# A change to a kernel

A Trainium2 kernel in raw Bass. Each change is traced through the code before it is run; then its result is given, and at the end why.

## The inputs

From the reference program:

~~~python
D_MODEL = 1024
BATCH = 1
SEQ = 256
DEPTH = 1
DEC_BATCH = 1
DEC_SEQ = 1024
PAST_LEN = 128
D_MIX = D_MODEL
CONV_W = D_MIX // 2
CONV_K = 3
N_HEADS = 4
V_DIM = (D_MIX // 2) // N_HEADS
QK_DIM = V_DIM // 2
QK_W = N_HEADS * QK_DIM
V_W = N_HEADS * V_DIM
N_GATES = 4
CHUNK = 128
N_EXPERTS = 16
EXPERT_FF = 1024
CAPACITY_FACTOR = 2
EPS = 1e-6
SPLITS = (CONV_W, 2 * CONV_W, 3 * CONV_W,
          3 * CONV_W + QK_W, 3 * CONV_W + 2 * QK_W,
          3 * CONV_W + 2 * QK_W + V_W, 3 * CONV_W + 2 * QK_W + 2 * V_W)
D_IN = 3 * CONV_W + 2 * QK_W + 2 * V_W + N_GATES * N_HEADS
kernel_name = "hybrid_conv_mlstm_ec_moe_encoder"
_drawn_inputs = setup_inputs
def setup_inputs(seed: int = 0) -> dict:
    key = jax.random.key(seed)
    ks = jax.random.split(key, 16)
    f32 = jnp.float32
    x_prompt = jax.random.normal(ks[0], (BATCH, SEQ, D_MODEL), f32)
    x_sample = jax.random.normal(ks[1], (DEC_BATCH, DEC_SEQ, D_MODEL), f32)
    norm1_g = 1.0 + 0.05 * jax.random.normal(ks[2], (DEPTH, D_MODEL), f32)
    w_in = jax.random.normal(ks[3], (DEPTH, D_MODEL, D_IN), f32) * D_MODEL ** -0.5
    conv_w = jax.random.normal(ks[4], (DEPTH, CONV_K, CONV_W), f32) * CONV_K ** -0.5
    i_bias = 0.1 * jax.random.normal(ks[5], (DEPTH, 2, N_HEADS), f32)
    f_bias = jnp.linspace(3.0, 6.0, N_HEADS, dtype=f32)[None, None, :] + \
        0.1 * jax.random.normal(ks[6], (DEPTH, 2, N_HEADS), f32)
    gate_bias = jnp.stack([i_bias[:, 0], f_bias[:, 0], i_bias[:, 1], f_bias[:, 1]], axis=1)
    head_norm_g = 1.0 + 0.05 * jax.random.normal(ks[7], (DEPTH, V_W), f32)
    w_out = jax.random.normal(ks[8], (DEPTH, D_MIX, D_MODEL), f32) * D_MIX ** -0.5
    norm2_g = 1.0 + 0.05 * jax.random.normal(ks[9], (DEPTH, D_MODEL), f32)
    w_router = jax.random.normal(ks[10], (DEPTH, D_MODEL, N_EXPERTS), f32) * D_MODEL ** -0.5
    w_gate = jax.random.normal(ks[11], (DEPTH, N_EXPERTS, D_MODEL, EXPERT_FF), f32) * D_MODEL ** -0.5
    w_up = jax.random.normal(ks[12], (DEPTH, N_EXPERTS, D_MODEL, EXPERT_FF), f32) * D_MODEL ** -0.5
    w_down = jax.random.normal(ks[13], (DEPTH, N_EXPERTS, EXPERT_FF, D_MODEL), f32) * EXPERT_FF ** -0.5
    final_g = 1.0 + 0.05 * jax.random.normal(ks[14], (D_MODEL,), f32)
    return {"x_prompt": x_prompt, "x_sample": x_sample, "norm1_g": norm1_g, "w_in": w_in,
            "conv_w": conv_w, "gate_bias": gate_bias, "head_norm_g": head_norm_g, "w_out": w_out,
            "norm2_g": norm2_g, "w_router": w_router, "w_gate": w_gate, "w_up": w_up,
            "w_down": w_down, "final_g": final_g}
def setup_inputs(seed=0):
    import zlib
    import numpy as np
    out = dict(_drawn_inputs(seed))
    spreads = {}
    factors = {'head_norm_g': 2.889, 'norm2_g': 3.206}
    for name, (base, spread) in spreads.items():
        noise = np.random.default_rng([zlib.crc32(name.encode()), seed]).standard_normal(out[name].shape)
        drawn = base * np.exp(spread * noise) if base else spread * noise
        out[name] = __import__('jax').numpy.asarray(drawn.astype(out[name].dtype))
    for name, factor in factors.items():
        out[name] = (out[name] * factor).astype(out[name].dtype)
    return out
~~~

## The kernel

This version passes the check below. Parts that the changes do not touch are left out, as marked.

~~~python
from contextlib import ExitStack
import concourse.bass as bass
from concourse import mybir
ALU = mybir.AluOpType
ACT = mybir.ActivationFunctionType
AX_X = mybir.AxisListType.X
F32 = mybir.dt.float32
F32R = mybir.dt.float32r
BF16 = mybir.dt.bfloat16
U32 = mybir.dt.uint32
P = 128
NEG = -1.0e30
# ... lines 13 to 19 left out
def hybrid_conv_mlstm_moe(nc, x_prompt, x_sample, norm1_g, w_in, conv_w, gate_bias, head_norm_g, w_out,
                          norm2_g, w_router, w_gate, w_up, w_down, final_g, y_prompt, y_sample):
    D = x_prompt.shape[2]
    SP_, SS_ = x_prompt.shape[1], x_sample.shape[1]
    T = SP_ + SS_
    KD = D // P
    NT = T // P
    NTP = SP_ // P
    CW = conv_w.shape[2]
    H = gate_bias.shape[2]
    DV = (D // 2) // H
    DK = DV // 2
    QK = H * DK
    VW = H * DV
    NE = w_gate.shape[1]
# ... lines 35 to 41 left out
    GATE_ROWS = 100
    ROWS = 36
# ... lines 44 to 48 left out
    qk_d = nc.dram_tensor("qk_d", (4, P, T), F32).ap()
    v_d = nc.dram_tensor("v_d", (T, VW), F32).ap()
    o_d = nc.dram_tensor("o_d", (T, VW), F32).ap()
# ... lines 52 to 58 left out
    groups = [(0, SP_)] + [(SP_ + i * 512, 512) for i in range(SS_ // 512)]
    BATCHES = [(0, 2), (2, 6), (6, NT)]
# ... lines 61 to 63 left out
    c_gates = c_o + VW
    CH = 256
    chunks = [("k", c_k, 0), ("q", c_q, 0)] + [("v", c_v + i * CH, i) for i in range(VW // CH)] + \
             [("o", c_o + i * CH, i) for i in range(VW // CH)]
# ... lines 68 to 78 stand in the diff
    for g in pgroups:
        if g[1] in EV_DVE:
            n_dve += 1
            ev_at.append(("dve", n_dve))
        else:
            n_act += 1
            ev_at.append(("act", n_act))
    NST = 4
    staged = [i for i, g in enumerate(pgroups) if g[1] in ("k", "q", "v", "o", "gb")]
    stage_no = {i: s for s, i in enumerate(staged)}
# ... lines 89 to 94 stand in the diff
        def sem(name):
            return out.enter_context(nc.semaphore(name))
        def keep(name, shape, dt=F32):
            return out.enter_context(nc.sbuf_tensor(name, shape, dt))
        psum = out.enter_context(nc.psum_tensor("psum", [P, 8, 512], F32))
        ident = keep("ident", [P, P])
        colS = keep("colS", [P, 36, 40])
# ... lines 102 to 118 stand in the diff
                for n, shape, dt in specs:
                    got[n] = s.enter_context(nc.sbuf_tensor(n, shape, dt))
                for part in inner:
                    with ExitStack() as t:
                        for n, shape, dt in part:
                            got[n] = t.enter_context(nc.sbuf_tensor(n, shape, dt))
            return got
        b = stage_buffers([
            ("hn_hi", [P, KD, T], F32R), ("hn_lo", [P, KD, T], F32R),
# ... lines 128 to 141 stand in the diff
            ("kTs", [P, 2, 2, P], F32), ("qz", [P, 2, H, P], F32), ("vs", [P, 2, H, VPAD], F32),
            ("og", [P, 2, VW], F32), ("negm", [P, 2, 2 * H, P], F32), ("inter", [P, 2, 4, P], F32),
            ("sts", [P, 2, 2, 2, VPAD], F32), ("cvs", [P, 2, CW // P, P], F32),
            ("X", [P, 2 * H, P], F32), ("E", [P, 2 * H, P], F32), ("SD", [P, 2 * H, P], F32),
            ("qs", [P, 2 * H, P], F32), ("hb", [P, H, DV], F32), ("ht", [P, H, DV], F32), ("junkh", [P, H, DV], F32),
            ("mix", [P, H, DV], F32), ("mxh", [P, 2, KD, P], F32R), ("mxl", [P, 2, KD, P], F32R),
# ... lines 148 to 151 left out
        RAW, RING = 8, 6
        PIECE = KD * CH
        f = stage_buffers([
            ("eraw", [P, RAW, PIECE], F32), ("ehi", [P, RING, PIECE], F32R), ("elo", [P, RING, PIECE], BF16),
            ("xg", [P, D], F32), ("xgp", [P, CH], F32),
            ("xc", [P, 2, KD, 2, NC], F32R), ("xb", [P, 2, KD, NC], BF16),
            ("gu", [P, 2, 2, 2, NC], F32), ("sg", [P, 2, NC], F32), ("hid", [P, KF, NC], F32),
            ("hc", [P, KF, 2, CAPS], F32R), ("hbf", [P, KF, CAPS], BF16),
            ("yt", [P, D], F32), ("yp", [P, CH], F32),
            ("idx", [P, 2, 2], U32), ("gcol", [P, 2], F32)])
        z = stage_buffers([("fx", [P, NT, D], F32), ("fq", [P, D], F32), ("gf", [P, D], F32),
# ... lines 163 to 169 stand in the diff
            "ld0 ld1 ld_mix0 ld_mix1 ld_x0 ld_x1 padded masked qs_done s_ps x_done e_done sd_done num_ps "
            "den_done hb_done ht_done hsum og_done mix_done mixT_ps mxh_done mxl_done o_ps x1_done "
# ... lines 172 to 176 left out
        x_in = (S["x_in0"], S["x_in1"], S["x_in2"])
        w_ind, stg = (S["w_in0"], S["w_in1"]), (S["st0"], S["st1"], S["st2"], S["st3"])
# ... lines 179 to 187 left out
        def rows_of(row):
            return row.partition_broadcast(P).rearrange("p a n -> p (a n)")
        seqs = [(0, NTP), (NTP, NT)]
# ... lines 191 to 193 left out
        def natural(ap2, lo, hi):
            return ap2[:, lo * P:hi * P]
        def reverse(ap2, lo, hi):
            return ap2[:, hi * P - 1:lo * P - 1:-1] if lo else ap2[:, hi * P - 1::-1]
# ... lines 198 to 216 left out
        def token_psum(bank, g):
            if g < 2:
                return psum[:, bank, :].rearrange("p (k t) -> p k t", k=4)
            return psum[:, bank, 0:CH].rearrange("p (c j t) -> p c j t", c=2, j=4)
# ... lines 221 to 242 stand in the diff
                    sp.wait_ge(S["rows_out"], 16 * 6)
                    for q in range(NST):
                        sp.wait_ge(stg[q], 16 * len([g for g in after_v if stage_no[g] % NST == q]))
                    with nc.allow_non_contiguous_dma(reason="decays by head"):
# ... lines 247 to 261 left out
            step_after = [5, 5] + [pgroups[g][0] + 1 for g in STATE_AT[:NT - 2]]
            for j in range(NCH + 1):
# ... lines 264 to 275 stand in the diff
                if n >= 2:
                    sp.wait_ge(S["num_ps"], n - 1)
# ... lines 278 to 303 left out
            sp.dma_start(d["hgb"][:, :], rows_of(head_norm_g)).then_inc(S["cst_in"], 16)
            sp.dma_start(d["g2b"][:, :], rows_of(norm2_g)).then_inc(S["cst_in"], 16)
# ... lines 306 to 312 left out
            sp.wait_ge(S["wo_lo"], KD)
# ... lines 314 to 345 left out
            sp.dma_start(z["gf"][:, :], rows_of(final_g.rearrange("(a d) -> a d", a=1))).then_inc(S["gf_in"], 16)
# ... lines 347 to 353 left out
        def _(pool):
            ch = Chain(pool, S["pool_ch"])
            ch(pool.memset(ident[:, :], 0.0))
            pool.affine_select(out=ident[:, :], in_=ident[:, :], compare_op=ALU.not_equal, fill=1.0, base=0,
                               pattern=[[-1, P]], channel_multiplier=1).then_inc(S["const"], 1)
            pool.memset(b["gbias"][:, :], 0.0).then_inc(S["zeroed"], 1)
# ... lines 360 to 370 stand in the diff
            pool.memset(b["LI"][:, :], 0.0).then_inc(S["zeroed"], 1)
            def store_group(i):
                _, kind, part, m, t0, w = pgroups[i]
                s = stage_no[i] % NST
                who, n = ev_at[i]
                pool.wait_ge(S["ev_act"] if who == "act" else S["ev_dve"], n)
                if kind in ("k", "q"):
                    dst = qk_d[(2 if kind == "k" else 0) + m, :, t0:t0 + w]
                elif kind in ("v", "o"):
                    dst = (v_d if kind == "v" else o_d)[m * P:(m + 1) * P, part * CH:(part + 1) * CH]
# ... lines 381 to 387 stand in the diff
                        for dr in range(2):
                            rows, dst = slice(32 * dr, 32 * dr + H), slice(4 * dr, 4 * dr + 4)
                            pool.dma_start(negm_d[dst, :], b["R"][rows, 4, :]).then_inc(S["rows_out"], 16)
                            pool.dma_start(inter_d[dst, :], b["R"][rows, 3, :]).then_inc(S["rows_out"], 16)
                            last = (P - 1, 0)[dr]
                            pool.dma_start(decay_d[dst, :], b["R"][rows, 3, last::P][:, 0:NT]
                                           ).then_inc(S["rows_out"], 16)
# ... lines 395 to 405 left out
            for s in range(NST):
                pool.wait_ge(stg[s], 16 * len([i for i in staged if stage_no[i] % NST == s]))
# ... lines 408 to 495 left out
        @block.scalar
        def _(act):
# ... lines 498 to 577 stand in the diff
                        act.activation(colS[:, 12 * k:12 * k + n, 0:ROWS],
                                       psum[:, k, 0:480].rearrange("p (a c) -> p a c", c=40)[:, 0:n, 0:ROWS], ACT.Copy
                                       ).then_inc(S["col_done"], 1)
            barrier(act, 1)
            def exponentials(n):
# ... lines 583 to 585 left out
                act.activation(d["E"][:, :, :], d["X"][:, :, :], ACT.Exp).then_inc(S["e_done"], 1)
            def out_high(h):
                act.wait_ge(wo_in[h], 16)
                for k in range(4 * h, 4 * h + 4):
                    act.activation(d["woh"][:, k, :], d["woraw"][:, k, :], ACT.Copy).then_inc(S["wo_hi"], 1)
            exponentials(0)
            out_high(0)
            for n in range(NT + 2):
# ... lines 594 to 617 left out
                if n >= 2:
# ... lines 619 to 621 left out
                    act.activation(d["tkT"][:, :, :], psum[:, 1:3, :].rearrange("p a (k t) -> p (a k) t", k=4),
                                   ACT.Copy).then_inc(S["tkT_done"], 1)
# ... lines 624 to 635 left out
                if n < NT:
                    act.wait_ge(S["mixT_ps"], n + 1)
                    act.activation(d["mxh"][:, n % 2, 4:8, :], psum[:, 5, :].rearrange("p (k t) -> p k t", k=4),
                                   ACT.Copy).then_inc(S["mxh_done"], 1)
# ... lines 640 to 654 left out
            def tokens_high(e, s, g, bank):
                act.wait_ge(S["exT_ps"], 3 * e + g + 1)
                act.activation(token_slots(f["xc"][:, s, :, 0, :], g), token_psum(bank, g), ACT.Copy
                               ).then_inc(S["xc_hi"], 1)
            def y_out(e, last=False):
                act.wait_ge(S["dn_ps"], 4 * e + 4)
                act.wait_ge(S["idx_cp"], 1 + 3 * e + (2 if last else 3))
                for h in range(2):
                    act.activation(f["yt"][:, 512 * h:512 * h + 512], psum[:, 4 + h, :], ACT.Copy,
                                   scale=f["gcol"][:, 0:1])
# ... lines 665 to 715 left out
        def _(dve):
            ch = Chain(dve, S["dve_ch"])
            def inverse_root(r, v, t):
                ch(dve.tensor_scalar(v, v, EPS, None, ALU.add))
                ch(dve.tensor_scalar(r.bitcast(U32), v.bitcast(U32), -0.5, float(0x5f3759df), ALU.mult, ALU.add))
                c = 1.0
                for _ in range(3):
                    ch(dve.tensor_tensor(t, r, r, ALU.mult))
                    ch(dve.tensor_tensor(t, t, v, ALU.mult))
                    ch(dve.scalar_tensor_tensor(r, t, -3.0 * c * c, r, ALU.add, ALU.mult))
                    c = -2.0 * c ** 3
# ... lines 727 to 758 stand in the diff
                return t2[0:ROWS, :].rearrange("r (c t) -> r c t", t=P)
            def gate_rows():
                dve.wait_ge(S["zeroed"], 6)
                dve.wait_ge(S["soft"], 1)
                r = slice(64, GATE_ROWS)
                ch(dve.scalar_tensor_tensor(b["GA"][r, :], b["GA"][r, :], 0.0, b["TM"][r, :], ALU.min, ALU.subtract))
                dve.tensor_copy(b["LF"][0:H, :], b["GA"][64:64 + H, :])
                dve.tensor_copy(b["LI"][0:H, :], b["GA"][0:H, :])
                for lo, hi in seqs:
                    dve.tensor_copy(natural(b["LF"][32:32 + H, :], lo, hi), reverse(b["GA"][96:96 + H, :], lo, hi))
                    i = dve.tensor_copy(natural(b["LI"][32:32 + H, :], lo, hi),
                                        reverse(b["GA"][32:32 + H, :], lo, hi))
                ch(i)
                zero = zrow[:, 0:1].to_broadcast([ROWS, P])
                for c in range(NT):
                    t = slice(c * P, (c + 1) * P)
# ... lines 775 to 780 stand in the diff
                        ch(dve.memset(b["mst"][:, c:c + 1], 0.0))
                    else:
                        ch(dve.tensor_tensor(b["mst"][:, c:c + 1], last_col(b["MM"], c - 1),
                                             last_col(b["LF"], c - 1), ALU.add))
                    ch(dve.tensor_tensor_scan(b["MM"][:, t], b["LI"][:, t], zero, b["mst"][:, c:c + 1],
                                              ALU.max, ALU.add))
                ends = by_chunk(b["MM"])[:, :, P - 1:P].to_broadcast([ROWS, NT, P])
                dve.tensor_tensor(by_chunk(b["GA"]), by_chunk(b["LI"]), ends, ALU.subtract).then_inc(S["rows_t"], 1)
                dve.tensor_copy(b["R"][0:H, 0, :], b["LI"][0:H, :])
                dve.tensor_scalar(b["R"][0:H, 4, :], b["MM"][0:H, :], -1.0, None, ALU.mult)
                for lo, hi in seqs:
                    dve.tensor_copy(reverse(b["R"][32:32 + H, 0, :], lo, hi), natural(b["LI"][32:32 + H, :], lo, hi))
                    i = dve.tensor_scalar(reverse(b["R"][32:32 + H, 4, :], lo, hi),
                                          natural(b["MM"][32:32 + H, :], lo, hi), -1.0, None, ALU.mult)
                i.then_inc(S["rows_nat"], 1)
                dve.wait_ge(S["rows_nat"], 1)
                dve.tensor_tensor(by_chunk(b["LI"]), b["mst"][:, :].rearrange("r (c a) -> r c a", a=1)
                                  .to_broadcast([ROWS, NT, P]), by_chunk(b["MM"]), ALU.subtract
                                  ).then_inc(S["rows_t"], 1)
                dve.tensor_tensor(b["LF"][:, :], b["LF"][:, :], b["MM"][:, :], ALU.add).then_inc(S["rows_t"], 1)
# ... lines 801 to 814 left out
            def update_states(i):
                dve.wait_ge(S["u_ps"], i + 1)
                if i + 1 < NT:
                    if i >= 1:
                        dve.wait_ge(st_out[(i - 1) % 2], 32 * ((i - 1) // 2 + 1))
                    for dr, c in ((0, fwd[i]), (1, bwd[i])):
                        for pr in range(2):
# ... lines 822 to 824 left out
                            else:
                                k = dve.scalar_tensor_tensor(new, b["ST"][:, i % 2, dr, pr, 0:VA],
                                                             b["dcb"][:, dr, pr, c:c + 1],
                                                             psum[:, 1 + dr, VPAD * pr:VPAD * pr + VA],
# ... lines 829 to 844 stand in the diff
                        for col in (0, SP_ + 1, SP_ + 2, T + 3):
                            i = dve.memset(b["CU"][:, m, col:col + 1], 0.0)
                    ch(i)
                for i in of_chunk[j]:
                    if i in STATE_AT:
                        update_states(STATE_AT.index(i))
                    if i in KEYS_AT:
                        weigh_keys(KEYS_AT.index(i))
                    _, kind, part, m, t0, w = pgroups[i]
# ... lines 854 to 860 stand in the diff
                        dve.tensor_tensor(b["CU"][:, m, t0 + off:t0 + off + w], src, b["gcS"][:, m, t0:t0 + w], ALU.mult
                                          ).then_inc(S["ev_dve"], 1)
                        if i == of_chunk[j][-1]:
                            dve.wait_ge(S["ev_dve"], ev_at[i][1])
                            for mm in range(2):
                                for s0, n, o in ((0, SP_, 0), (SP_, SS_, 2)):
# ... lines 867 to 872 left out
                    else:
                        s = stage_no[i]
                        if s >= NST:
                            dve.wait_ge(stg[s % NST], 16 * (s // NST))
                        dve.tensor_tensor(b["stage"][:, s % NST, 0:w], src, b["CV"][:, m, t0:t0 + w], ALU.mult
                                          ).then_inc(S["ev_dve"], 1)
# ... lines 879 to 920 left out
            def out_low(h):
                for k in range(4 * h, 4 * h + 4):
                    dve.wait_ge(S["wo_hi"], k + 1)
                    dve.tensor_tensor(d["wol"][:, k, :], d["woraw"][:, k, :], d["woh"][:, k, :].bitcast(F32),
                                      ALU.subtract).then_inc(S["wo_lo"], 1)
# ... lines 926 to 929 left out
            for n in range(NT + 2):
# ... lines 931 to 988 left out
                if n < NT:
                    dve.wait_ge(S["mxh_done"], 2 * n + 2)
                    dve.tensor_tensor(d["mxl"][:, s, 4:8, :], psum[:, 5, :].rearrange("p (k t) -> p k t", k=4),
                                      d["mxh"][:, s, 4:8, :].bitcast(F32), ALU.subtract).then_inc(S["mxl_done"], 1)
                if 1 <= n <= NT:
# ... lines 994 to 1002 left out
                    dve.scalar_tensor_tensor(d["tk"][:, q, :], d["x1"][:, q, :], d["mt"][:, q, 1, :], d["g2b"][:, :],
                                             ALU.mult, ALU.mult).then_inc(S["tk_done"], 1)
# ... lines 1005 to 1035 left out
            dve.tensor_copy(IDX[:, :, :], by_expert(psum[:, 5, 0:2 * PROMPT])).then_inc(S["sel_done"], 1)
            dve.wait_ge(S["selT_ps"], 2)
            dve.tensor_copy(GC[:, :, :], by_expert(psum[:, 4, 0:2 * PROMPT])).then_inc(S["sel_done"], 1)
            def low(e, s, j):
                dve.wait_ge(S["ehi"], NB * e + j + 1)
                dve.tensor_tensor(f["elo"][:, j % RING, :], f["eraw"][:, raw_slot(s, j), :],
                                  f["ehi"][:, j % RING, :].bitcast(F32), ALU.subtract).then_inc(S["elo"], 1)
            def tokens_low(e, s, g, bank):
                dve.wait_ge(S["xc_hi"], 3 * e + g + 1)
                dve.tensor_tensor(token_slots(f["xc"][:, s, :, 1, :], g), token_psum(bank, g),
                                  token_slots(f["xc"][:, s, :, 0, :], g).bitcast(F32), ALU.subtract
                                  ).then_inc(S["xc_lo"], 1)
# ... lines 1048 to 1096 left out
            for n in range(NT):
# ... lines 1098 to 1101 left out
                dve.scalar_tensor_tensor(z["fx"][:, n, :], z["fx"][:, n, :], z["fs"][:, 1, n:n + 1], z["gf"][:, :],
                                         ALU.mult, ALU.mult).then_inc(S["f_y"], 1)
        @block.tensor
        def _(pe):
# ... lines 1106 to 1115 stand in the diff
                pe.wait_ge(l1[i % 2], 16 * 4 * (i // 2 + 1))
                if i == 0:
                    pe.wait_ge(S["col_done"], 3)
# ... lines 1119 to 1125 left out
            def chunk_sums(i):
# ... lines 1127 to 1129 left out
                for dr in range(2):
                    for pr in range(2):
                        for half in range(2):
                            h = 2 * pr + half
# ... lines 1134 to 1141 stand in the diff
                if i in KEYS_AT:
                    transpose_keys(KEYS_AT.index(i))
# ... lines 1144 to 1152 stand in the diff
                if i >= 4:
                    who, c = ev_at[i - 4]
                    pe.wait_ge(S["ev_act"] if who == "act" else S["ev_dve"], c)
                for k in range(KD):
                    if kind in ("v", "o"):
                        t = slice(m * P, (m + 1) * P)
# ... lines 1159 to 1180 stand in the diff
                        for q in range(3):
                            a = colslot(c, q)
                            tr = pe.transpose(psum[:, a // 12, (a % 12) * 40:(a % 12) * 40 + ROWS],
                                              b["R"][:, q, c * P:(c + 1) * P], ident[0:ROWS, 0:ROWS])
                            if a % 12 == 11 or a == 3 * NT - 1:
                                tr.then_inc(S["colT_ps"], 1)
# ... lines 1187 to 1272 left out
            pe.transpose(psum[:, 5, 0:SEL], GIF[:, :], ident[0:SEL, 0:SEL]).then_inc(S["selT_ps"], 1)
            pe.transpose(psum[:, 4, 0:SEL], GV[:, :], ident[0:SEL, 0:SEL]).then_inc(S["selT_ps"], 1)
# ... lines 1275 to 1283 left out
            def products(o, j, c, x, xb):
                hi = gate_up_tiles(f["ehi"][:, j % RING, :])
                lo = gate_up_tiles(f["elo"][:, j % RING, :])
# ... lines 1287 to 1358 left out
~~~

## The check

Each version is built for the chip and then run in the instruction-level simulator with its race detector on. The run must end, and the outputs must be finite and agree with the reference within bounds. A version can fail by a data race, a semaphore race, a deadlock, NaN or inf, wrong values, a read of memory that it has not written, or a refusal by the build. The simulator fills memory that was never written with NaN and refuses most reads of bytes that still belong to an earlier tile.

## Change 1, to the kernel above

~~~diff
--- before.py
+++ after.py
@@ -68,11 +68,14 @@
     for i in range(CW // CH):
         chunks += [("gc", c_gc + i * CH, i), ("u", c_u + i * CH, i), ("gb", c_gb + i * CH, i)]
     NCH = len(chunks)
-    pgroups = [(-1, "gate", 0, 0, t0, w) for t0, w in groups]
+    pgroups = []
+    for t0, w in groups:
+        pgroups += [(-1, "gate", 0, 0, t0, w)]
+        pgroups += [(j, chunks[j][0], 0, m, t0, w) for j in range(2) for m in range(2)]
     for j, (kind, _, part) in enumerate(chunks):
         if kind in ("v", "o"):
             pgroups += [(j, kind, part, t, 0, CH) for t in range(NT)]
-        else:
+        elif j >= 2:
             pgroups += [(j, kind, part, m, t0, w) for m in range(2) for t0, w in groups]
     EV_DVE = ("u", "gb")
     ev_at, n_act, n_dve = [], 0, 0
@@ -89,6 +92,7 @@
     of_chunk = {j: [i for i, g in enumerate(pgroups) if g[0] == j] for j in range(-1, NCH)}
     KEYS_AT = [of_chunk[5][0] + 4 * i for i in range(NT)]
     STATE_AT = [g + 3 for g in KEYS_AT]
+    EXPS_AT = [of_chunk[2][3], of_chunk[2][5], of_chunk[2][7]]
     after_v = [i for i in staged if pgroups[i][1] in ("k", "q", "v")]
     out = ExitStack()
     with out:
@@ -102,17 +106,6 @@
         zrow = keep("zrow", [ROWS, 1])
         aff = keep("aff", [P, NT, NE])
         logit_max = keep("logit_max", [P, NT, 4])
-        HALF2, PROMPT = 32, 64
-        SEL = PROMPT + NE
-        AFF = keep("AFF", [SEL, SS_ // 2])
-        GV = keep("GV", [SEL, P])
-        GI = keep("GI", [SEL, P], U32)
-        GIF = keep("GIF", [SEL, P])
-        GV2 = keep("GV2", [NE, P])
-        GI2 = keep("GI2", [NE, P])
-        from_first = keep("from_first", [NE, P])
-        GC = keep("GC", [P, NE, 2])
-        IDX = keep("IDX", [P, NE, 2], U32)
         def stage_buffers(specs, *inner):
             got = {}
             with ExitStack() as s:
@@ -128,14 +121,25 @@
             ("wraw", [P, 2, KD, CH], F32), ("whi", [P, 2, KD, CH], F32R), ("wlo", [P, 2, KD, CH], F32R),
             ("stage", [P, NST, 512], F32),
             ("graw", [P, KD, 4 * H], F32), ("gbias", [P, 1], F32), ("cw", [P, 3, CW // P], F32),
-            ("wg_hi", [P, KD, P], F32R), ("wg_lo", [P, KD, P], F32R), ("mst", [ROWS, NT], F32),
+            ("GA", [P, T], F32), ("g1c", [P, KD], F32), ("wg_hi", [P, KD, P], F32R), ("wg_lo", [P, KD, P], F32R), ("mst", [ROWS, NT], F32),
             ("st1", [P, 3, NT], F32)],
-            [("xa", [P, NT, D], F32), ("g1", [P, D], F32), ("sq1", [P, D], F32)],
-            [("R", [ROWS, 5, T], F32), ("GA", [P, T], F32), ("LI", [ROWS, T], F32), ("LF", [ROWS, T], F32),
+            [("xa", [P, NT, D], F32), ("sq1", [P, D], F32)],
+            [("R", [ROWS, 5, T], F32), ("LI", [ROWS, T], F32), ("LF", [ROWS, T], F32),
              ("MM", [ROWS, T], F32), ("TM", [P, T], F32)],
             [("gcS", [P, 2, T], F32), ("CU", [P, 2, T + 4], F32), ("CV", [P, 2, T], F32),
              ("kT1", [P, 2, 2, 2, P], F32), ("v1", [P, 2, 2, H, VPAD], F32), ("wk", [P, 2, H, DK], F32),
              ("ST", [P, 2, 2, 2, VPAD], F32), ("dcb", [P, 2, 2, NT], F32)])
+        HALF2, PROMPT = 32, 64
+        SEL = PROMPT + NE
+        AFF = keep("AFF", [SEL, SS_ // 2])
+        GV = keep("GV", [SEL, P])
+        GI = keep("GI", [SEL, P], U32)
+        GIF = keep("GIF", [SEL, P])
+        GV2 = keep("GV2", [NE, P])
+        GI2 = keep("GI2", [NE, P])
+        from_first = keep("from_first", [NE, P])
+        GC = keep("GC", [P, NE, 2])
+        IDX = keep("IDX", [P, NE, 2], U32)
         d = stage_buffers([
             ("woh", [P, KD, D], F32R), ("wol", [P, KD, D], F32R),
             ("masks", [P, 2, P], F32), ("hgb", [P, VW], F32), ("g2b", [P, D], F32), ("wr", [P, KD, NE], F32),
@@ -163,7 +167,7 @@
                            ("fs", [P, 4, NT], F32)])
         S = {n: sem("s_" + n) for n in (
             "bar act_ch dve_ch pool_ch "
-            "x_in0 x_in1 x_in2 g1_in xg_done const zeroed small_in sumsq xn_done xT_ps hn_hi hn_lo "
+            "x_in0 x_in1 x_in2 g1_in g1_small const zeroed small_in sumsq xn_done xT_ps hn_hi hn_lo "
             "w_in0 w_in1 wg_hi wg_lo w_hi w_lo proj ev_act ev_dve st0 st1 st2 st3 "
             "soft rows_t rows_exp rows_nat rows_out colT_ps "
             "cst_in dcb_in col_done wo_in0 wo_in1 wo_hi wo_lo l1_0 l1_1 kT_ps wk_done u_ps st_upd st_out0 st_out1 "
@@ -221,22 +225,33 @@
         block = out.enter_context(nc.Block())
         @block.sync
         def _(sp):
-            for i, (lo, hi) in enumerate(BATCHES):
+            def load_tokens(i):
+                lo, hi = BATCHES[i]
                 for n in range(lo, hi):
                     sp.dma_start(b["xa"][:, n, :], x_chunk[n]).then_inc(x_in[i], 16)
-                if i == 0:
-                    sp.dma_start(b["g1"][:, :], rows_of(norm1_g)).then_inc(S["g1_in"], 16)
-                if i == 1:
-                    sp.wait_ge(S["zeroed"], 1)
-                    with nc.allow_non_contiguous_dma(reason="gate columns, biases and taps"):
-                        sp.dma_start(b["graw"][:, :, :], w_in[0, :, c_gates:c_gates + 4 * H]
-                                     .rearrange("(k p) n -> p k n", p=P)).then_inc(S["small_in"], 16)
-                        for row, g in ((0, 0), (32, 2), (64, 1), (96, 3)):
-                            sp.dma_start(b["gbias"][row:row + H, 0:1], gate_bias[0, g, :]
-                                         .rearrange("(h a) -> h a", a=1)).then_inc(S["small_in"], 16)
-                        for k in range(3):
-                            sp.dma_start(b["cw"][:, k, :], conv_w[0, k, :].rearrange("(c p) -> p c", p=P)
-                                         ).then_inc(S["small_in"], 16)
+            def load_chunk(j):
+                if j >= 2:
+                    sp.wait_ge(S["w_lo"], j - 1)
+                col = chunks[j][1]
+                sp.dma_start(b["wraw"][:, j % 2, :, :], w_in[0, :, col:col + CH]
+                             .rearrange("(k p) n -> p k n", p=P)).then_inc(w_ind[j % 2], 16)
+            load_tokens(0)
+            sp.wait_ge(S["zeroed"], 1)
+            with nc.allow_non_contiguous_dma(reason="gate columns, gains, biases and taps"):
+                sp.dma_start(b["g1c"][:, :], norm1_g[0].rearrange("(k p) -> p k", p=P)).then_inc(S["g1_in"], 16)
+                sp.dma_start(b["graw"][:, :, :], w_in[0, :, c_gates:c_gates + 4 * H]
+                             .rearrange("(k p) n -> p k n", p=P)).then_inc(S["g1_in"], 16)
+            load_chunk(0)
+            load_tokens(1)
+            load_chunk(1)
+            with nc.allow_non_contiguous_dma(reason="biases and taps"):
+                for row, g in ((0, 0), (32, 2), (64, 1), (96, 3)):
+                    sp.dma_start(b["gbias"][row:row + H, 0:1], gate_bias[0, g, :]
+                                 .rearrange("(h a) -> h a", a=1)).then_inc(S["small_in"], 16)
+                for k in range(3):
+                    sp.dma_start(b["cw"][:, k, :], conv_w[0, k, :].rearrange("(c p) -> p c", p=P)
+                                 ).then_inc(S["small_in"], 16)
+            load_tokens(2)
             def load_state_step(i):
                 if i == 0:
                     sp.wait_ge(S["colT_ps"], 3)
@@ -264,12 +279,8 @@
                 for i in range(NT):
                     if step_after[i] == j - 1:
                         load_state_step(i)
-                if j < NCH:
-                    if j >= 2:
-                        sp.wait_ge(S["w_lo"], j - 1)
-                    col = chunks[j][1]
-                    sp.dma_start(b["wraw"][:, j % 2, :, :], w_in[0, :, col:col + CH]
-                                 .rearrange("(k p) n -> p k n", p=P)).then_inc(w_ind[j % 2], 16)
+                if 2 <= j < NCH:
+                    load_chunk(j)
             barrier(sp, 1)
             def load_scan(n):
                 s, t = n % 2, tokens_of(n)
@@ -360,11 +371,6 @@
             ch(pool.memset(zrow[:, :], 0.0))
             pool.memset(b["wg_hi"][:, :, :].bitcast(F32), 0.0).then_inc(S["zeroed"], 1)
             pool.memset(b["wg_lo"][:, :, :].bitcast(F32), 0.0).then_inc(S["zeroed"], 1)
-            pool.wait_ge(S["g1_in"], 16)
-            for n in range(NT):
-                pool.wait_ge(S["sumsq"], n + 1)
-                pool.tensor_tensor(b["xa"][:, n, :], b["xa"][:, n, :], b["g1"][:, :], ALU.mult
-                                   ).then_inc(S["xg_done"], 1)
             pool.wait_ge(S["hn_lo"], NT)
             pool.memset(b["R"][:, :, :], 0.0).then_inc(S["zeroed"], 1)
             pool.memset(b["LF"][:, :], 0.0).then_inc(S["zeroed"], 1)
@@ -381,7 +387,7 @@
                 else:
                     dst = conv_d[2 * part + m, :, t0:t0 + w]
                 pool.dma_start(dst, b["stage"][:, s, 0:w]).then_inc(stg[s], 16)
-                if i == of_chunk[1][-1]:
+                if i == of_chunk[2][-1]:
                     pool.wait_ge(S["rows_nat"], 1)
                     pool.wait_ge(S["rows_exp"], 9)
                     with nc.allow_non_contiguous_dma(reason="one decay a chunk"):
@@ -498,80 +504,105 @@
             ch = Chain(act, S["act_ch"])
             def tokens_high(n):
                 act.wait_ge(S["xT_ps"], n + 1)
-                act.activation(b["hn_hi"][:, :, n * P:(n + 1) * P], psum[:, 2 * (n % 3):2 * (n % 3) + 2, :]
+                act.activation(b["hn_hi"][:, :, n * P:(n + 1) * P], psum[:, 2 * (n % 2):2 * (n % 2) + 2, :]
                                .rearrange("p a (k t) -> p (a k) t", k=4), ACT.Copy).then_inc(S["hn_hi"], 1)
-            for lo, hi in BATCHES:
-                act.wait_ge(x_in[BATCHES.index((lo, hi))], 16 * (hi - lo))
+            def token_sums(i, lo, hi):
+                act.wait_ge(x_in[i], 16 * (BATCHES[i][1] - BATCHES[i][0]))
                 for n in range(lo, hi):
                     if n >= 1:
                         act.wait_ge(S["sumsq"], n)
                     act.activation(b["sq1"][:, :], b["xa"][:, n, :], ACT.Square, scale=D ** -0.5,
                                    accum_out=b["st1"][:, 0, n:n + 1]).then_inc(S["sumsq"], 1)
-                if lo == 0:
-                    for n in range(lo, hi):
-                        tokens_high(n)
-                elif hi < NT:
-                    act.wait_ge(S["small_in"], 16 * 8)
-                    act.wait_ge(S["zeroed"], 3)
-                    for row, g in ((0, 0), (32, 2), (64, 1), (96, 3)):
-                        w = act.activation(b["wg_hi"][:, :, row:row + H], b["graw"][:, :, g * H:(g + 1) * H], ACT.Copy)
-                    w.then_inc(S["wg_hi"], 1)
-            for n in range(BATCHES[0][1], NT):
-                tokens_high(n)
             def split_high(j):
                 act.wait_ge(w_ind[j % 2], 16 * (j // 2 + 1))
                 if j >= 2:
                     act.wait_ge(S["proj"], of_chunk[j - 2][-1] + 1)
-                act.activation(b["whi"][:, j % 2, :, :], b["wraw"][:, j % 2, :, :], ACT.Copy).then_inc(S["w_hi"], 1)
+                for k in range(KD):
+                    w = act.activation(b["whi"][:, j % 2, k, :], b["wraw"][:, j % 2, k, :], ACT.Copy,
+                                       scale=b["g1c"][:, k:k + 1])
+                w.then_inc(S["w_hi"], 1)
+            def evict(i):
+                j, kind, part, m, t0, w = pgroups[i]
+                act.wait_ge(S["proj"], i + 1)
+                src = psum[:, 4 + i % 4, 0:w]
+                if kind in ("k", "q", "v", "o"):
+                    s = stage_no[i]
+                    if s >= NST:
+                        act.wait_ge(stg[s % NST], 16 * (s // NST))
+                    dst = b["stage"][:, s % NST, 0:w]
+                if kind == "gate":
+                    if i == 0:
+                        act.wait_ge(S["small_in"], 16 * 7)
+                    e = act.activation(b["GA"][0:GATE_ROWS, t0:t0 + w], psum[0:GATE_ROWS, 4 + i % 4, 0:w],
+                                       ACT.Identity, bias=b["gbias"][0:GATE_ROWS, 0:1])
+                elif kind == "q":
+                    e = act.activation(dst, src, ACT.Copy, scale=DK ** -0.5)
+                elif kind == "o":
+                    e = act.activation(dst, src, ACT.Sigmoid)
+                elif kind == "gc":
+                    if part == 0 and m == 0 and t0 == 0:
+                        act.wait_ge(S["colT_ps"], 3)
+                        act.wait_ge(S["rows_out"], 16 * 6)
+                    if part > 0:
+                        act.wait_ge(S["ev_dve"], ev_at[of_chunk[j - 2][-1]][1])
+                    e = act.activation(b["gcS"][:, m, t0:t0 + w], src, ACT.Copy)
+                else:
+                    e = act.activation(dst, src, ACT.Copy)
+                e.then_inc(S["ev_act"], 1)
+            token_sums(0, 0, 2)
+            act.wait_ge(S["zeroed"], 3)
+            act.wait_ge(S["g1_small"], 1)
+            for row, g in ((0, 0), (32, 2), (64, 1), (96, 3)):
+                w = act.activation(b["wg_hi"][:, :, row:row + H], b["graw"][:, :, g * H:(g + 1) * H], ACT.Copy)
+            w.then_inc(S["wg_hi"], 1)
             split_high(0)
-            for j in range(-1, NCH):
-                if 0 <= j < NCH - 1:
+            tokens_high(0)
+            tokens_high(1)
+            token_sums(1, 2, 6)
+            split_high(1)
+            for i in range(3):
+                evict(i)
+            tokens_high(2)
+            tokens_high(3)
+            evict(3)
+            token_sums(2, 6, 7)
+            tokens_high(4)
+            evict(4)
+            token_sums(2, 7, 8)
+            tokens_high(5)
+            token_sums(2, 8, NT)
+            evict(5)
+            evict(6)
+            tokens_high(6)
+            tokens_high(7)
+            evict(7)
+            tokens_high(8)
+            evict(8)
+            tokens_high(9)
+            for i in range(9, len(pgroups)):
+                j, kind = pgroups[i][0], pgroups[i][1]
+                if j >= 2 and i == of_chunk[j][0] and j + 1 < NCH:
                     split_high(j + 1)
-                for i in of_chunk[j]:
-                    _, kind, part, m, t0, w = pgroups[i]
-                    if kind in EV_DVE:
-                        continue
-                    act.wait_ge(S["proj"], i + 1)
-                    src = psum[:, 4 + (i + 2) % 4, 0:w]
-                    if kind in ("k", "q", "v", "o"):
-                        s = stage_no[i]
-                        if s >= NST:
-                            act.wait_ge(stg[s % NST], 16 * (s // NST))
-                        dst = b["stage"][:, s % NST, 0:w]
-                    if kind == "gate":
-                        if i == 0:
-                            act.wait_ge(S["hn_lo"], NT)
-                        e = act.activation(b["GA"][0:GATE_ROWS, t0:t0 + w], psum[0:GATE_ROWS, 4 + (i + 2) % 4, 0:w],
-                                           ACT.Identity, bias=b["gbias"][0:GATE_ROWS, 0:1])
-                    elif kind == "q":
-                        e = act.activation(dst, src, ACT.Copy, scale=DK ** -0.5)
-                    elif kind == "o":
-                        e = act.activation(dst, src, ACT.Sigmoid)
-                    elif kind == "gc":
-                        if part == 0 and m == 0 and t0 == 0:
-                            act.wait_ge(S["colT_ps"], 3)
-                            act.wait_ge(S["rows_out"], 16 * 6)
-                        if part > 0:
-                            act.wait_ge(S["ev_dve"], ev_at[of_chunk[j - 2][-1]][1])
-                        e = act.activation(b["gcS"][:, m, t0:t0 + w], src, ACT.Copy)
-                    else:
-                        e = act.activation(dst, src, ACT.Copy)
-                    e.then_inc(S["ev_act"], 1)
-                if j == -1:
-                    act.wait_ge(S["ev_act"], 3)
+                if kind not in EV_DVE:
+                    evict(i)
+                if i == of_chunk[-1][-1]:
+                    act.wait_ge(S["ev_act"], i + 1)
                     r = slice(64, GATE_ROWS)
                     ch(act.activation(b["TM"][r, :], b["GA"][r, :], ACT.Abs))
                     ch(act.activation(b["TM"][r, :], b["TM"][r, :], ACT.Exp, scale=-1.0))
                     act.activation(b["TM"][r, :], b["TM"][r, :], ACT.Ln, bias=1.0).then_inc(S["soft"], 1)
-                if j == 0:
+                if i == of_chunk[0][-1]:
+                    split_high(2)
+                if i in EXPS_AT:
+                    k = EXPS_AT.index(i)
+                    q, src, scale = ((1, b["GA"], 1.0), (3, b["LI"], 1.0), (2, b["LF"], -1.0))[k]
                     act.wait_ge(S["zeroed"], 4)
-                    for k, (q, src, scale) in enumerate(((1, b["GA"], 1.0), (3, b["LI"], 1.0), (2, b["LF"], -1.0))):
-                        act.wait_ge(S["rows_t"], k + 1)
-                        act.activation(b["R"][0:H, q, :], src[0:H, :], ACT.Exp, scale=scale).then_inc(S["rows_exp"], 1)
-                        for lo, hi in seqs:
-                            act.activation(reverse(b["R"][32:32 + H, q, :], lo, hi), natural(src[32:32 + H, :], lo, hi),
-                                           ACT.Exp, scale=scale).then_inc(S["rows_exp"], 1)
-                if j == 1:
+                    act.wait_ge(S["rows_t"], k + 1)
+                    act.activation(b["R"][0:H, q, :], src[0:H, :], ACT.Exp, scale=scale).then_inc(S["rows_exp"], 1)
+                    for lo, hi in seqs:
+                        act.activation(reverse(b["R"][32:32 + H, q, :], lo, hi), natural(src[32:32 + H, :], lo, hi),
+                                       ACT.Exp, scale=scale).then_inc(S["rows_exp"], 1)
+                if i == of_chunk[3][2]:
                     for k in range(3):
                         act.wait_ge(S["colT_ps"], k + 1)
                         n = min(12, 3 * NT - 12 * k)
@@ -727,32 +758,45 @@
                 ch(dve.tensor_scalar(r, r, 1.0 / c, None, ALU.mult))
             def tokens_low(n):
                 dve.wait_ge(S["hn_hi"], n + 1)
-                dve.tensor_tensor(b["hn_lo"][:, :, n * P:(n + 1) * P], psum[:, 2 * (n % 3):2 * (n % 3) + 2, :]
+                dve.tensor_tensor(b["hn_lo"][:, :, n * P:(n + 1) * P], psum[:, 2 * (n % 2):2 * (n % 2) + 2, :]
                                   .rearrange("p a (k t) -> p (a k) t", k=4),
                                   b["hn_hi"][:, :, n * P:(n + 1) * P].bitcast(F32), ALU.subtract
                                   ).then_inc(S["hn_lo"], 1)
-            for lo, hi in BATCHES:
+            def scale_tokens(i):
+                lo, hi = BATCHES[i]
                 dve.wait_ge(S["sumsq"], hi)
                 inverse_root(b["st1"][:, 1, lo:hi], b["st1"][:, 0, lo:hi], b["st1"][:, 2, lo:hi])
                 for n in range(lo, hi):
-                    dve.wait_ge(S["xg_done"], n + 1)
                     dve.tensor_scalar(b["xa"][:, n, :], b["xa"][:, n, :], b["st1"][:, 1, n:n + 1], None, ALU.mult
                                       ).then_inc(S["xn_done"], 1)
-                if 0 < lo and hi < NT:
-                    dve.wait_ge(S["wg_hi"], 1)
-                    for row, g in ((0, 0), (32, 2), (64, 1), (96, 3)):
-                        w = dve.tensor_tensor(b["wg_lo"][:, :, row:row + H], b["graw"][:, :, g * H:(g + 1) * H],
-                                              b["wg_hi"][:, :, row:row + H].bitcast(F32), ALU.subtract)
-                    w.then_inc(S["wg_lo"], 1)
-                if hi < NT:
-                    for n in range(lo, hi):
-                        tokens_low(n)
-            for n in range(*BATCHES[-1]):
-                tokens_low(n)
             def split_low(j):
                 dve.wait_ge(S["w_hi"], j + 1)
-                dve.tensor_tensor(b["wlo"][:, j % 2, :, :], b["wraw"][:, j % 2, :, :],
-                                  b["whi"][:, j % 2, :, :].bitcast(F32), ALU.subtract).then_inc(S["w_lo"], 1)
+                for k in range(KD):
+                    w = dve.scalar_tensor_tensor(b["wlo"][:, j % 2, k, :], b["wraw"][:, j % 2, k, :],
+                                                 b["g1c"][:, k:k + 1], b["whi"][:, j % 2, k, :].bitcast(F32),
+                                                 ALU.mult, ALU.subtract)
+                w.then_inc(S["w_lo"], 1)
+            dve.wait_ge(S["g1_in"], 32)
+            dve.tensor_tensor(b["graw"][:, :, :], b["graw"][:, :, :], b["g1c"][:, :].rearrange("p (k a) -> p k a", a=1)
+                              .to_broadcast([P, KD, 4 * H]), ALU.mult).then_inc(S["g1_small"], 1)
+            scale_tokens(0)
+            tokens_low(0)
+            tokens_low(1)
+            dve.wait_ge(S["wg_hi"], 1)
+            for row, g in ((0, 0), (32, 2), (64, 1), (96, 3)):
+                w = dve.tensor_tensor(b["wg_lo"][:, :, row:row + H], b["graw"][:, :, g * H:(g + 1) * H],
+                                      b["wg_hi"][:, :, row:row + H].bitcast(F32), ALU.subtract)
+            w.then_inc(S["wg_lo"], 1)
+            split_low(0)
+            scale_tokens(1)
+            tokens_low(2)
+            tokens_low(3)
+            split_low(1)
+            tokens_low(4)
+            tokens_low(5)
+            scale_tokens(2)
+            for n in range(6, NT):
+                tokens_low(n)
             def last_col(t2, c):
                 return t2[0:ROWS, (c + 1) * P - 1:(c + 1) * P]
             def by_chunk(t2):
@@ -775,6 +819,7 @@
                     i = dve.tensor_tensor_scan(b["LF"][:, t], b["LF"][:, t], zero, 0.0, ALU.add, ALU.add)
                 ch(i)
                 ch(dve.tensor_tensor(b["LI"][:, :], b["LI"][:, :], b["LF"][:, :], ALU.subtract))
+                split_low(2)
                 for c in range(NT):
                     t = slice(c * P, (c + 1) * P)
                     if c in starts:
@@ -829,16 +874,14 @@
                                                              ALU.mult, ALU.add)
                     k.then_inc(S["st_upd"], 1)
                     dve.wait_ge(S["st_upd"], i + 2)
-            split_low(0)
-            for j in range(-1, NCH):
-                if 0 <= j < NCH - 1:
+            gate_rows()
+            for j in range(2, NCH):
+                if j + 1 < NCH:
                     split_low(j + 1)
-                if j == 0:
-                    gate_rows()
-                if j >= 0 and of_chunk[j][0] == KEYS_AT[0]:
+                if of_chunk[j][0] == KEYS_AT[0]:
                     dve.wait_ge(S["colT_ps"], 3)
                     dve.wait_ge(S["rows_out"], 16 * 6)
-                if j >= 0 and chunks[j][0] == "gc" and chunks[j][2] == 0:
+                if chunks[j][0] == "gc" and chunks[j][2] == 0:
                     dve.wait_ge(S["colT_ps"], 3)
                     dve.wait_ge(S["rows_out"], 16 * 6)
                     for m in range(2):
@@ -854,7 +897,7 @@
                     if kind not in EV_DVE:
                         continue
                     dve.wait_ge(S["proj"], i + 1)
-                    src = psum[:, 4 + (i + 2) % 4, 0:w]
+                    src = psum[:, 4 + i % 4, 0:w]
                     off = 1 if t0 < SP_ else 3
                     if kind == "u":
                         dve.wait_ge(S["ev_act"], ev_at[of_chunk[j - 1][-1]][1])
@@ -1106,10 +1149,10 @@
             pe.wait_ge(S["const"], 1)
             def transpose_tokens(n):
                 pe.wait_ge(S["xn_done"], n + 1)
-                if n >= 3:
-                    pe.wait_ge(S["hn_lo"], n - 2)
+                if n >= 2:
+                    pe.wait_ge(S["hn_lo"], n - 1)
                 for k in range(KD):
-                    i = pe.transpose(psum[:, 2 * (n % 3) + k // 4, (k % 4) * P:(k % 4 + 1) * P],
+                    i = pe.transpose(psum[:, 2 * (n % 2) + k // 4, (k % 4) * P:(k % 4 + 1) * P],
                                      b["xa"][:, n, k * P:(k + 1) * P], ident[:, :])
                 i.then_inc(S["xT_ps"], 1)
             def transpose_keys(i):
@@ -1134,8 +1177,9 @@
                             mm = pe.matmul(psum[64 * half:64 * half + 64, 1 + dr, VPAD * pr:VPAD * pr + VA],
                                            b["wk"][:, dr, h, :], b["v1"][:, i % 2, dr, h, 0:VA], start=True, stop=True)
                 mm.then_inc(S["u_ps"], 1)
-            for n in range(BATCHES[1][1]):
-                transpose_tokens(n)
+            AFTER = {2: (2, 3), 3: (4,), 4: (5,), 6: (6, 7), 7: (8,), 8: (9,)}
+            transpose_tokens(0)
+            transpose_tokens(1)
             for i, (j, kind, part, m, t0, w) in enumerate(pgroups):
                 if i in STATE_AT:
                     chunk_sums(STATE_AT.index(i))
@@ -1144,9 +1188,6 @@
                 if kind == "gate":
                     if i == 0:
                         pe.wait_ge(S["wg_lo"], 1)
-                    if i == 1:
-                        for n in range(*BATCHES[2]):
-                            transpose_tokens(n)
                     pe.wait_ge(S["hn_lo"], (t0 + w) // P)
                 elif i == of_chunk[j][0]:
                     pe.wait_ge(S["w_lo"], j + 1)
@@ -1159,22 +1200,24 @@
                         xh, xl = b["hn_hi"][:, k, t], b["hn_lo"][:, k, t]
                         wh, wl = b["whi"][:, j % 2, k, :], b["wlo"][:, j % 2, k, :]
                         pairs = ((xh, wh), (xh, wl), (xl, wh))
-                        o = psum[:, 4 + (i + 2) % 4, 0:w]
+                        o = psum[:, 4 + i % 4, 0:w]
                     else:
                         t = slice(t0, t0 + w)
                         xh, xl = b["hn_hi"][:, k, t], b["hn_lo"][:, k, t]
                         if kind == "gate":
                             wh, wl = b["wg_hi"][:, k, 0:GATE_ROWS], b["wg_lo"][:, k, 0:GATE_ROWS]
-                            o = psum[0:GATE_ROWS, 4 + (i + 2) % 4, 0:w]
+                            o = psum[0:GATE_ROWS, 4 + i % 4, 0:w]
                         else:
                             c = slice(m * P, (m + 1) * P)
                             wh, wl = b["whi"][:, j % 2, k, c], b["wlo"][:, j % 2, k, c]
-                            o = psum[:, 4 + (i + 2) % 4, 0:w]
+                            o = psum[:, 4 + i % 4, 0:w]
                         pairs = ((wh, xh), (wh, xl), (wl, xh))
                     for a, (lhs, rhs) in enumerate(pairs):
                         mm = pe.matmul(o, lhs, rhs, start=(k == 0 and a == 0), stop=(k == KD - 1 and a == 2))
                 mm.then_inc(S["proj"], 1)
-                if i == of_chunk[1][-1]:
+                for n in AFTER.get(i, ()):
+                    transpose_tokens(n)
+                if i == of_chunk[2][-1]:
                     pe.wait_ge(S["rows_nat"], 1)
                     pe.wait_ge(S["rows_exp"], 9)
                     for c in range(NT):
~~~

### Trace

1. Hunks in order.
- `pgroups`: gate, k and q groups are interleaved by token range.
- `EXPS_AT` is added.
- AFF, GV, GI, GIF, GV2, GI2, from_first, GC and IDX are allocated after `b`. `GA` moves to the outer part of `b`, `g1c` is new, `g1` is gone.
- Semaphore `xg_done` is replaced by `g1_small`.
- sync: `load_tokens` and `load_chunk` are reordered. `g1_in` now gets two DMAs and `small_in` seven.
- gpsimd: the `g1` multiply is removed. The decay stores move to the end of chunk 2.
- scalar: token banks become `2 * (n % 2)`, weights are scaled by `g1c`, and an explicit evict order is written.
- vector: `scale_tokens`, `split_low` with `g1c`, a new order, group banks `4 + i % 4`.
- tensor: the `AFTER` table, with `transpose_tokens` waiting on `hn_lo >= n - 1`.

2. Group numbers. SP_=256, SS_=1024, so T=1280, NT=10 and groups are (0,256), (256,512), (768,512). New list: 0 gate, 1-2 k, 3-4 q; 5 gate, 6-7 k, 8-9 q; 10 gate, 11-12 k, 13-14 q. Chunk 2 is 15..24, chunk 3 is 25..34, chunk 5 begins at 45. `KEYS_AT` runs 45..81. The first three kinds still hold 15 groups, so later numbers do not move.

3. Space, in bytes per partition.
- Outer `b`: hn 81920, wraw/whi/wlo 49152, stage 8192, graw, gbias and cw 564, GA 5120, g1c 32, wg 8192, mst and st1 160. Sum 153332.
- Against before, the outer part grows by 5152. The keeps beneath it shrink by AFF 2048, six tiles of 512, and GC and IDX at 128 each except that IDX is 16*2*4=128: 2048+3072+256=5376.
- The third inner part is unchanged, so its peak drops by 224. The first inner part loses `g1` (4096) and the second loses `GA` (5120). No peak grows, and the previous version built. `d` still lies above the same total of keeps. Space closes.

4. The moved keeps now share bytes with `b`. The printed accesses (`IDX`, `GC`, transposes of `GIF`, `GV`) come in later stages. The first writes of AFF are in omitted lines and cannot be judged.

5. New operand `g1c`. Who orders its first read? Sync issues both DMAs with `then_inc(S["g1_in"], 16)`, and vector waits `g1_in` at 32, the full total of two DMAs. Vector scales `graw` and increments `g1_small`; scalar waits `act.wait_ge(S["g1_small"], 1)` before wg_hi and `split_high(0)`. A [P,1] scale operand is legal on both engines. `small_in` totals 4+3=7, matching `16 * 7`. Values agree too: low is raw*g - high.

6. Removed gpsimd block: it held waits on `g1_in` and `sumsq`. The multiply is gone, and the scaling on vector still waits `sumsq >= hi`, so the Square read of `xa` is ordered before the in-place write.

7. PSUM banks. Tokens use 0..3 and groups 4..7. For n=2, banks 0-1 are reused after `hn_lo >= 1`; n=9 waits for 8, the release of token 7. Group i waits for the eviction of i-4, in the same bank. Ordered.

8. First trips for progress.
- Tensor: T0, T1, g0 (wg_lo 1, hn_lo 2), g1 (w_lo 1), g2, T2, T3, g3 (w_lo 2), T4, g4, T5, g5 (hn_lo 6), g6, T6, T7.
- Scalar: sums 0-1, wg_hi, high split 0, tokens_high 0 and 1, sums 2-5, high split 1, evict 0, 1, 2, tokens_high 2 and 3, evict 3.
- Vector: scale 0-1, tokens_low 0 and 1, wg_lo, split_low(0), scale 2-5, tokens_low 2 and 3, split_low(1), tokens_low 4 and 5.
T2 needs xn_done 3, which follows sumsq 6, issued on scalar before evict 0. g3 needs split_low(1), which follows tokens_low(3), T3 and g2. All of these can be met.

9. Middle trip on scalar: sum 6, tokens_high(4), evict(4), sum 7, tokens_high(5), sums 8 and 9, evict(5), evict(6). Group 5 needs hn_lo 6, given by tokens_low(5) after tokens_high(5). Evict(5) writes GA, now outside the `xa` overlay, with no stage slot. It runs.

10. Evict(6): does its stage slot become free? `staged` begins 1, 2, 3, 4, 6, so `stage_no[6] = 4`. Then `if s >= NST: act.wait_ge(stg[s % NST], 16 * (s // NST))` is `stg[0] >= 16`. The only printed increment of stg is `pool.dma_start(dst, b["stage"][:, s, 0:w]).then_inc(stg[s], 16)` inside `store_group`, for group 1.

11. When can gpsimd issue that store? Its program runs the memsets, then `pool.wait_ge(S["hn_lo"], NT)`, that is 10, then the memsets of R, LF and LI, and only then comes `def store_group`. The calls are in omitted lines, but a call cannot precede the definition, so each store lies after the wait for 10 on an in-order stream.

12. Who brings hn_lo to 10? Vector `tokens_low(6)` waits `dve.wait_ge(S["hn_hi"], 7)`. The seventh hn_hi increment is scalar `tokens_high(6)`, written after `evict(6)`. At the stop hn_hi is 6 and hn_lo is 6. The cycle is: scalar evict(6) waits for stg[0]; gpsimd waits for hn_lo 10; vector waits for hn_hi 7; that is behind evict(6). Formerly all tokens_high calls preceded any eviction, so the same gpsimd wait was harmless.

13. Could other work break the cycle? Tensor can finish g6, T6 and T7, and sync can finish its token loads, but neither increments hn_hi, hn_lo or stg. The stop holds on every schedule.

14. Remaining places. `AFTER` covers tokens 2..9, each before group 10 needs hn_lo 10. `split_low(2)` inside `gate_rows` and the exponentials at 18, 20, 22 come after the stop.

15. Weighing: the printed accesses before evict(6) are ordered by semaphores, and space does not grow. The four-step cycle at evict(6) is certain and comes first. The forecast is that execution stops with scalar, gpsimd and vector waiting on each other.

Verdict before the run: it deadlocks (chance of passing: 3 in 100).

### Result

The version deadlocked.

~~~text
DeadlockException: Deadlock detected!
simulate(): machine quiescent with 50 timeline(s) still parked — deadlock:
  core 0 I-1105: parked on SemWait { wait: SyncWait { sync_type: semaphore, id: 126, ant_name: Some("s_st0"), wait_mode: sem_ge_imm, wait_value: Some(16), wait_reg: None }, receive_overhead_ns: 8 }
  core 0 I-2270: parked on SemWait { wait: SyncWait { sync_type: semaphore, id: 115, ant_name: Some("s_hn_hi"), wait_mode: sem_ge_imm, wait_value: Some(7), wait_reg: None }, receive_overhead_ns: 7 }
  core 0 I-4671: parked on SemWait { wait: SyncWait { sync_type: semaphore, id: 116, ant_name: Some("s_hn_lo"), wait_mode: sem_ge_imm, wait_value: Some(7), wait_reg: None }, receive_overhead_ns: 29 }
[cut]
~~~

## Trying a fix

Steps 10 to 12 found this. `s_st0` at 16 is the scalar wait in `evict(6)`; `s_hn_hi` at 7 is vector `tokens_low(6)`; `s_hn_lo` at 7 is tensor token 8, a victim. The cut part likely holds gpsimd at 10. Stores 1 to 4 must precede that wait.

~~~diff
--- before.py
+++ after.py
@@ -372,9 +372,10 @@
             pool.memset(b["wg_hi"][:, :, :].bitcast(F32), 0.0).then_inc(S["zeroed"], 1)
             pool.memset(b["wg_lo"][:, :, :].bitcast(F32), 0.0).then_inc(S["zeroed"], 1)
-            pool.wait_ge(S["hn_lo"], NT)
-            pool.memset(b["R"][:, :, :], 0.0).then_inc(S["zeroed"], 1)
-            pool.memset(b["LF"][:, :], 0.0).then_inc(S["zeroed"], 1)
-            pool.memset(b["LI"][:, :], 0.0).then_inc(S["zeroed"], 1)
             def store_group(i):
+                if i == staged[NST]:
+                    pool.wait_ge(S["hn_lo"], NT)
+                    pool.memset(b["R"][:, :, :], 0.0).then_inc(S["zeroed"], 1)
+                    pool.memset(b["LF"][:, :], 0.0).then_inc(S["zeroed"], 1)
+                    pool.memset(b["LI"][:, :], 0.0).then_inc(S["zeroed"], 1)
                 _, kind, part, m, t0, w = pgroups[i]
                 s = stage_no[i] % NST
~~~

Stores 1 to 4 now free the slots for evictions 6 to 9, and `hn_lo` reaches 10 before gpsimd must store group 6. The memsets still follow the last use of `xa` and precede `gate_rows` through `zeroed` at 6. The first later store wait, for group 11, comes after all tokens. The risk is the left-out calls, which likely pass `staged` in order, and the first writes of the moved `AFF` and its neighbours, which were never reached. Chance of passing: 77 in 100.

The patched version passed the check.

The pass confirms that the cycle is gone and that the left-out calls bring stores 1 to 3 ahead of group 6, which the try guessed; the place of store 4 it does not settle. No chip ran it. It cures the fault. Stores 6, 7 and 8 stay behind the wait for the last tokens, as in change 1. "Stores 1 to 4 must precede that wait" is false for 4: `evict(9)`, which reuses its slot, follows `tokens_high(9)`.

## Why change 1 failed

The deciding rule comes from the code: each engine's own stream meets its waits in order, so a store written behind a wait cannot free a slot that this wait depends on. A chip would hang too (not run); the Trainium skill, "Debugging Trainium Hangs", names unsatisfiable semaphore waits as a cause. In the first kernel every `tokens_high` preceded the first eviction, which protected these lines.

The trace in hindsight. The forecast was right; steps 10 to 12 decided it. Step 13 let tensor finish g6, T6 and T7; g7 follows, and then `transpose_tokens(8)` stops as well, a victim of the cycle. Step 11 placed the left-out store calls after the definition of `store_group`; the patched version, which moves the wait and the three memsets into that function and passes, agrees with this. Step 4 rested on left-out lines for the first writes of AFF; the patched version keeps that allocation and settles it for the simulator only.

To carry over. When evictions through a ring of staging slots are moved ahead of work that once preceded them all, follow the engine that frees the slots from the start of its stream, and check that no wait before a store needs work now placed behind the reuse of the slot that this store frees.
